# A change to a kernel

A Trainium2 kernel in Tile. Each change is traced through the code before it is run; then its result is given, and at the end why.

## The inputs

From the reference program:

~~~python
D_MODEL = 1024
BATCH = 1
SEQ = 256
DEPTH = 2
DEC_BATCH = 8
DEC_SEQ = 4
PAST_LEN = 2048
PAGE_SIZE = 128
N_A_LAYERS = DEPTH // 2
N_B_LAYERS = DEPTH - N_A_LAYERS
GLA_HEADS = 4
GLA_QK = D_MODEL // 2
GLA_V = D_MODEL
GLA_DK = GLA_QK // GLA_HEADS
GLA_DV = GLA_V // GLA_HEADS
GLA_RANK = 16
GLA_TAU = 16.0
GLA_CHUNK = 64
GLA_IN = 2 * GLA_QK + GLA_V + GLA_RANK + GLA_V
GLA_NORM_EPS = 1e-6
DIL_HEADS = 16
DIL_HD = D_MODEL // DIL_HEADS
DIL_WINDOWS = (128, 512, 2048)
DIL_DILATIONS = (1, 4, 16)
N_GROUPS = len(DIL_WINDOWS)
MAX_WINDOW = max(DIL_WINDOWS)
DIL_SCALE = DIL_HD ** -0.5
ROPE_THETA = 10000.0
D_FF = 2816
FFN_RES = 0.5
ALPHA = (2 * DEPTH) ** 0.25
BETA = (8 * DEPTH) ** -0.25
LN_EPS = 1e-5
N_MOD = 9
kernel_name = 'yoco_gla_dilated_macaron_step'
_drawn_inputs = setup_inputs
def setup_inputs(seed: int = 0) -> dict:
    key = jax.random.key(seed)
    ks = iter(jax.random.split(key, 32))
    def nrm(shape, s):
        return jax.random.normal(next(ks), shape, jnp.float32) * s
    wb = min(MAX_WINDOW, PAST_LEN)
    return {
        'x_prompt': nrm((BATCH, SEQ, D_MODEL), 1.0),
        'x_sample': nrm((DEC_BATCH, DEC_SEQ, D_MODEL), 1.0),
        'state_gla': nrm((N_A_LAYERS, DEC_BATCH, GLA_HEADS, GLA_DK, GLA_DV), 1.0),
        'cache_k': nrm((DEC_BATCH, wb, DIL_HEADS, DIL_HD), 1.0),
        'cache_v': nrm((DEC_BATCH, wb, DIL_HEADS, DIL_HD), 1.0),
        'c_prompt': nrm((BATCH, D_MODEL), 1.0),
        'c_sample': nrm((DEC_BATCH, D_MODEL), 1.0),
        'w_ada': nrm((DEPTH, D_MODEL, N_MOD * D_MODEL), 0.01),
        'b_ada': nrm((DEPTH, N_MOD * D_MODEL), 0.01),
        'ln_g': 1.0 + nrm((DEPTH, 3, D_MODEL), 0.02),
        'ln_b': nrm((DEPTH, 3, D_MODEL), 0.02),
        'w_ffn1_up': nrm((DEPTH, D_MODEL, 2 * D_FF), D_MODEL ** -0.5),
        'w_ffn1_down': nrm((DEPTH, D_FF, D_MODEL), D_FF ** -0.5 * BETA),
        'w_ffn2_up': nrm((DEPTH, D_MODEL, 2 * D_FF), D_MODEL ** -0.5),
        'w_ffn2_down': nrm((DEPTH, D_FF, D_MODEL), D_FF ** -0.5 * BETA),
        'w_in_a': nrm((N_A_LAYERS, D_MODEL, GLA_IN), D_MODEL ** -0.5),
        'w_gate2_a': nrm((N_A_LAYERS, GLA_RANK, GLA_QK), GLA_RANK ** -0.5),
        'b_gate_a': nrm((N_A_LAYERS, GLA_QK), 0.1),
        'g_onorm_a': 1.0 + nrm((N_A_LAYERS, GLA_DV), 0.02),
        'w_out_a': nrm((N_A_LAYERS, GLA_V, D_MODEL), GLA_V ** -0.5 * BETA),
        'w_ada_kv': nrm((D_MODEL, 2 * D_MODEL), 0.01),
        'b_ada_kv': nrm((2 * D_MODEL,), 0.01),
        'w_kv': nrm((D_MODEL, 2 * DIL_HEADS * DIL_HD), D_MODEL ** -0.5),
        'w_q_b': nrm((N_B_LAYERS, D_MODEL, N_GROUPS * DIL_HEADS * DIL_HD), D_MODEL ** -0.5),
        'w_out_b': nrm((N_B_LAYERS, DIL_HEADS * DIL_HD, D_MODEL), (DIL_HEADS * DIL_HD) ** -0.5 * BETA),
    }
def setup_inputs(seed=0):
    import zlib
    import numpy as np
    out = dict(_drawn_inputs(seed))
    spreads = {}
    factors = {'g_onorm_a': 8.0, 'b_ada_kv': 3.975}
    for name, (base, spread) in spreads.items():
        noise = np.random.default_rng([zlib.crc32(name.encode()), seed]).standard_normal(out[name].shape)
        drawn = base * np.exp(spread * noise) if base else spread * noise
        out[name] = jnp.asarray(drawn.astype(out[name].dtype))
    for name, factor in factors.items():
        out[name] = (out[name] * factor).astype(out[name].dtype)
    return out
~~~

## The kernel

This version passes the check below. Parts that the changes do not touch are left out, as marked.

~~~python
import math
from collections import deque
from contextlib import ExitStack
import numpy as np
import concourse.bass as bass
from concourse import mybir
F32 = mybir.dt.float32
F32R = mybir.dt.float32r
BF16 = mybir.dt.bfloat16
U8 = mybir.dt.uint8
AF = mybir.ActivationFunctionType
ALU = mybir.AluOpType
AX = mybir.AxisListType
PSUM = bass.MemoryType.PSUM
P = 128
D = 1024
DC = D // P
NP = 256
NB = 8
TS = 4
NS = NB * TS
NT = NP + NS
FF = 2816
FC = FF // P
DEPTH = 2
ALPHA = (2 * DEPTH) ** 0.25
FFN_RES = 0.5
LN_EPS = 1e-5
GLA_H = 4
DK = 128
DV = 256
GLA_EPS = 1e-6
TAU = 16.0
PAST = 2048
DILS = (1, 4, 16)
WINS = (128, 512, 2048)
NEG = -1.0e30
LEVELS = (64, 32, 16, 8, 4, 2, 1)
RAW_BUFS = 11
SPLIT_BUFS = 4
GAP = 2
ON_DVE = (0, 1, 4)
NQ = 72
J2 = 96
GAPS = (1, 1, 4, 1)
START = 5
def host_constants():
    c = {}
    c["ident"] = np.eye(P, dtype=np.float32)
    half = 32
    inv = (10000.0 ** (-np.arange(half) / half)).astype(np.float32)
    pos = np.concatenate([np.arange(NP), np.tile(PAST + np.arange(TS), NB)]).astype(np.float32)
    ang = (inv[:, None].astype(np.float32) * pos[None, :]).astype(np.float32)
    cos, sin = np.cos(ang).astype(np.float32), np.sin(ang).astype(np.float32)
    t = np.stack([np.concatenate([cos, cos]), np.concatenate([-sin, sin])])
    c["rope"] = np.ascontiguousarray(np.tile(t, (1, 2, 1)).transpose(1, 0, 2))
    c["ropeq"] = c["rope"] * np.float32(0.125)
    i = np.arange(P)
    c["tri"] = (i[:, None] <= i[None, :]).astype(np.float32)
    n = np.arange(NS)
    bt = (n[:, None] <= n[None, :]) & (n[:, None] // TS == n[None, :] // TS)
    c["btri"] = bt.astype(np.float32)
    pm = np.zeros((P, len(LEVELS) + 1, P), np.float32)
    j_, i_ = i[:, None], i[None, :]
    pm[:, 0] = j_ == i_
    for x, s in enumerate(LEVELS):
        pm[:, x + 1] = (j_ // (2 * s) == i_ // (2 * s)) & (j_ % (2 * s) < s) & (i_ % (2 * s) >= s)
    c["gmask"] = pm
    c["gdiag"] = pm[:, 0].astype(np.float32)
    sm = np.zeros((P, 3, P), np.float32)
    same = j_ // NS == i_ // NS
    sm[:, 0] = pm[:, 0]
    for x, s in enumerate((2, 1)):
        sm[:, x + 1] = same & (j_ // (2 * s) == i_ // (2 * s)) & (j_ % (2 * s) < s) & (i_ % (2 * s) >= s)
    c["smask"] = sm
    c["qbm"] = np.broadcast_to((n[None, :] // TS == np.arange(NB)[:, None]), (P, NB, NS)).astype(np.float32).copy()
    c["kbm"] = ((i[:, None] % NS) // TS == np.arange(NB)[None, :]).astype(np.float32)
    m0 = np.full((P, 3, 128), NEG, np.float32)
    m1 = np.full((P, 3, 256), NEG, np.float32)
    for g, (w, dl) in enumerate(zip(WINS, DILS)):
        d = i[:, None] - np.arange(128)[None, :]
        m0[:, g][(d >= 0) & (d <= w) & (d % dl == 0)] = 0
        d = 128 + i[:, None] - np.arange(256)[None, :]
        m1[:, g][(d >= 0) & (d <= w) & (d % dl == 0)] = 0
    c["pmask"] = np.concatenate([m0.reshape(P, -1), m1.reshape(P, -1)], axis=1)
    tr = i % TS
    g0 = np.zeros((P, TS, 33), np.float32)
    for tp in range(TS):
        g0[:, tp, 0] = np.where(tp < tr, NEG, 0)
        g0[:, tp, 32] = np.where(tp <= tr, 0, NEG)
# ... lines 91 to 103 left out
class Stream:
    def __init__(self, nc, pool, jobs, pin):
        self.nc, self.pool, self.jobs, self.pin = nc, pool, jobs, pin
        self.nd = self.np = self.nx = self.rel = 0
        self.pieces = [(i, k0, min(n, j["nk"] - k0)) for i, j in enumerate(jobs) for n in (min(4, 1024 // j["nc"]),)
                       for k0 in range(0, j["nk"], n)]
        self.parts = [x for x, (i, k0, nk) in enumerate(self.pieces) if jobs[i]["kind"] == "w"]
        self.raw, self.split, self.freed, self.of = {}, {}, set(), {}
        for x, (i, k0, nk) in enumerate(self.pieces):
            self.of.setdefault(i, []).append(x)
        self.handlers = {}
    def pump(self, upto=10 ** 9):
        while self.nd < upto and self.nd < len(self.pieces) and self.nd < self.rel + RAW_BUFS:
            i, k0, nk = self.pieces[self.nd]
            t = self.pool.tile([P, 1024], F32, name=f"raw{self.nd}", tag="raw", bufs=RAW_BUFS)
            v = t[0:self.jobs[i].get("rows", P), 0:nk * self.jobs[i]["nc"]].rearrange("p (k c) -> p k c", k=nk)
            self.load(v, self.jobs[i], k0, nk)
            self.raw[self.nd] = v
            self.nd += 1
    def load(self, v, j, k0, nk):
        if j["kind"] == "first":
            for m in range(2):
                self.nc.sync.dma_start(v[:, :, 256 * m:256 * m + 256], j["src"][:, k0:k0 + nk, m])
        elif "tiles" in j:
            self.nc.sync.dma_start(v[:, 0, :], j["tiles"][k0])
        else:
            self.nc.sync.dma_start(v, j["src"][:, k0:k0 + nk, :])
    def free(self, i):
        self.freed.update(self.of[i])
        self.release()
    def release(self):
        while self.rel in self.freed:
            self.rel += 1
        self.pump()
    def rows(self, i):
        v = [self.raw.pop(x) for x in self.of[i]]
        return v, [t[:, k, :] for t in v for k in range(t.shape[1])]
    def part(self, low="dve"):
        x = self.parts[self.np]
        if x >= self.nd:
            return None
        self.np += 1
        i = self.pieces[x][0]
        self.split_part(self.split.setdefault(i, Weight()), self.jobs[i], self.raw.pop(x), f"{x}", low)
        self.freed.add(x)
        self.release()
        return True
    def split_part(self, w, j, src, name, low="dve"):
        cols, nk = j["nc"], src.shape[1]
        hv, lo = [self.pool.tile([P, 1024], F32R, name=q + name, tag=q, bufs=SPLIT_BUFS)[:, 0:nk * cols]
                  .rearrange("p (k c) -> p k c", c=cols) for q in ("hi", "lo")]
        self.pin("act", self.nc.scalar.activation(hv, src, AF.Copy))
        eng = self.nc.vector if low == "dve" else self.nc.gpsimd
        self.pin(low, eng.tensor_tensor(out=lo, in0=src, in1=hv.bitcast(F32), op=ALU.subtract))
        w.append([y.rearrange("p k (m c) -> p m k c", c=min(P, cols)) for y in (hv, lo)])
    def aside(self, t, j):
        v = t.rearrange("p (k c) -> p k c", c=j["nc"])
        self.load(v, j, 0, j["nk"])
        return v
    def prep(self, i):
        self.pump()
        while self.np < len(self.parts) and self.pieces[self.parts[self.np]][0] <= i and self.part():
            pass
    def more(self, n, low="dve"):
        self.pump()
        while n and self.np < len(self.parts) and self.part(low):
            n -= 1
    def fill(self, limit=None):
        while self.nx < len(self.jobs) and self.jobs[self.nx]["kind"] == "ada":
            if limit is not None:
                if limit == 0:
                    return
                limit -= 1
            i = self.nx
            self.prep(i + 1)
            self.nx += 1
            self.handlers["ada"](self.jobs[i], self.rows(i)[1])
            self.free(i)
    def take(self, key):
        self.fill()
        i = self.nx
        assert self.jobs[i]["key"] == key, (self.jobs[i]["key"], key)
        self.prep(i + (self.jobs[i]["kind"] != "first"))
        self.nx += 1
        if self.jobs[i]["kind"] == "w":
            return self.split.pop(i)
        return i, *self.rows(i)
def weight_job(key, w, c0, cols, k0=0, nk=8):
    src = w[k0 * P:(k0 + nk) * P, c0:c0 + cols].rearrange("(k p) c -> p k c", p=P)
    return dict(kind="w", key=key, src=src, nk=nk, nc=cols)
# ... lines 194 to 207 left out
def ada_src(I, l, mod, i):
    w = I["w_ada"][l] if l < DEPTH else I["w_ada_kv"]
    return w[2 * i * P:(2 * i + 2) * P, mod * D:(mod + 1) * D].rearrange("(k p) c -> p k c", p=P)
def job_list(I):
    def ada(l, mod):
        for i in range(4):
            yield dict(kind="ada", key=("ada", l, mod, i), src=ada_src(I, l, mod, i), nk=2, nc=D)
    def adas(*which):
        return [j for l, m in which for j in ada(l, m)]
    def ffn(l, n):
        up, dn = I[f"w_ffn{n}_up"][l], I[f"w_ffn{n}_down"][l]
        out = []
        for i in range(FC // 2):
            out.append(weight_job(("a", l, n, i), up, 256 * i, 256))
            out.append(weight_job(("u", l, n, i), up, FF + 256 * i, 256))
        for cb in range(4):
            for q, (k0, nk) in enumerate(((0, 8), (8, 8), (16, 6))):
                out.append(weight_job(("d", l, n, cb, q), dn, 256 * cb, 256, k0, nk))
        return out
# ... lines 227 to 249 left out
    for j in range(4):
        for h in range(2):
            src = I["w_ada"][0, 4 * h * P:4 * h * P + 4 * P, 0:2 * D].rearrange("(k p) (m c) -> p k m c", p=P, m=2)
            jobs.append(dict(kind="first", key=("first", j, h), src=src[:, :, :, 256 * j:256 * j + 256], nk=4, nc=512))
    x = GAP
    jobs += weave(ffn(0, 1)[2:], adas((0, 2), (0, 3), (0, 4)), lead=2, span=28) + adas((0, 5))[2:] + adas((0, 6))[:x]
    jobs += weave(gla + wr[:2], adas((0, 6))[x:] + adas((0, 7)), lead=5) + [st[0], st[1], wr[2], st[2], st[3], wr[3]] + wo + adas((0, 8))[1:] + adas((1, 0))[:x]
    jobs += weave(ffn(0, 2), adas((1, 0))[x:] + adas((1, 1), (2, 0), (2, 1)), lead=4, span=30)
    jobs += adas((1, 2))[2:] + adas((1, 3))[:x] + kv
    jobs += weave(ffn(1, 1), adas((1, 3))[x:] + adas((1, 4)), lead=4, span=30) + adas((1, 5))[2:] + adas((1, 6))[:x]
    jobs += weave(wq, adas((1, 6))[x:] + adas((1, 7)), lead=4) + ca + wob + adas((1, 8))[2:]
    jobs += ffn(1, 2)
    return jobs
def cache_job(I, name, g, b, tp, key):
    c = I[name][b].rearrange("s h e -> s (h e)")
    if g == 1:
        v = c[1536:2048, :].rearrange("(j t) f -> j t f", t=4)
        return dict(kind="r", key=key, src=v[:, 2 * tp:2 * tp + 2, :], nk=2, nc=D)
    v = c.rearrange("(j t) f -> j t f", t=16)
    tiles = [v[32 * i:32 * i + 32, 0:TS, :] for i in ((0, 1) if tp == 0 else (2,))]
    return dict(kind="r", key=key, tiles=tiles, nk=len(tiles), nc=D)
def body(tc, I, O, C, dbg=None):
    nc = tc.nc
    ctx = ExitStack()
    cp = ctx.enter_context(tc.tile_pool(name="cp", bufs=1))
    pp = ctx.enter_context(tc.tile_pool(name="pp", bufs=1))
    sp = ctx.enter_context(tc.tile_pool(name="sp", bufs=1))
    psA = ctx.enter_context(tc.tile_pool(name="psA", bufs=4, space=PSUM))
    psB = ctx.enter_context(tc.tile_pool(name="psB", bufs=3, space=PSUM))
    psD = ctx.enter_context(tc.tile_pool(name="psD", bufs=1, space=PSUM))
    uid = [0]
    def nm(s):
        uid[0] += 1
        return f"{s}_{uid[0]}"
    def bankA():
        return psA.tile([P, 512], F32, name=nm("pa"), tag="pa", bufs=4)
    def bankB():
        return psB.tile([P, 512], F32, name=nm("pb"), tag="pb", bufs=3)
    def dump(name, ap):
        if dbg is not None:
            dbg(nc, name, ap)
    V, A, G, T = nc.vector, nc.scalar, nc.gpsimd, nc.tensor
    def bc(ap, axis, n):
        u = ap.unsqueeze(axis)
        shape = list(u.shape)
        shape[axis] = n
        return u.to_broadcast(shape)
    ident = cp.tile([P, P], F32, name="ident")
    ones = cp.tile([P, P], F32, name="ones")
    eps_ln = cp.tile([P, 1], F32, name="eps_ln")
    eps_gla = cp.tile([P, 1], F32, name="eps_gla")
# ... lines 301 to 304 left out
    mods = cp.tile([P, 160, 9], F32, name="mods")
    bT = cp.tile([P, 160], F32, name="bT")
    gT = cp.tile([P, 96 + 2], F32, name="gT")
    cT = cp.tile([P, DC, 32], F32, name="cT")
    G.memset(cT, 0.0)
    ax = pp.tile([P, DC, NT], F32, name="ax")
    z = pp.tile([P, DC, NT], F32, name="z")
    def split_pair():
        return [pp.tile([P, DC, NT], F32R, name=nm(t), tag=t, bufs=1) for t in ("xh", "xl")]
    chains = {}
    def pin(chain, ins):
        last = chains.get(chain)
        if last is not None:
            tc.add_manual_dep(ins.ins, last.ins.name, mybir.DependencyInfo(mybir.DependencyClass.NoSync,
                              mybir.DependencyReason.DATA), reason="order")
        chains[chain] = ins
        return ins
    S = Stream(nc, sp, job_list(I), pin)
    adap = ctx.enter_context(tc.tile_pool(name="adap", bufs=1))
    mstack = ExitStack()
    mkp = mstack.enter_context(tc.tile_pool(name="mkp", bufs=1))
    gm = mkp.tile([P, len(LEVELS) + 1, P], U8, name="gm")
    sm = mkp.tile([P, 3, P], U8, name="sm")
    fstack = ExitStack()
    fp0 = fstack.enter_context(tc.tile_pool(name="fp0", bufs=1))
    jfirst = [weight_job(None, I["w_ffn1_up"][0], FF * i, 256) for i in range(2)]
    with tc.tile_pool(name="init", bufs=1) as ip:
        craw = ip.tile([72, P], F32, name="craw")
        A.dma_start(craw[0:8, :], I["c_prompt"].rearrange("b (k p) -> (b k) p", p=P))
        A.dma_start(craw[8:72, :], I["c_sample"].rearrange("b (k p) -> (b k) p", p=P))
        warm = ip.tile([P, 1], F32, name="warm0")
        A.activation(warm, eps_ln, AF.Silu)
        S.pump(4)
        xp = ip.tile([P, 2, D], F32, name="xp")
        nc.sync.dma_start(xp, I["x_prompt"][0].rearrange("(t p) d -> p t d", p=P))
        xs = ip.tile([NS, D], F32, name="xs")
        nc.sync.dma_start(xs, I["x_sample"].rearrange("b t d -> (b t) d"))
        wfirst = [S.aside(fp0.tile([P, 2048], F32, name=nm("w0"), tag=f"w{i}"), j) for i, j in enumerate(jfirst)]
        S.pump()
        ba = ip.tile([72, 2, P], F32, name="ba")
        A.dma_start(ba, I["b_ada"].rearrange("l (r c) -> r l c", c=P))
        bb = ip.tile([114, P], F32, name="bb")
        A.dma_start(bb[0:16, :], I["b_ada_kv"].rearrange("(r c) -> r c", c=P))
        A.dma_start(bb[16:64, :], I["ln_g"].rearrange("l s (r c) -> (l s r) c", c=P))
        A.dma_start(bb[64:112, :], I["ln_b"].rearrange("l s (r c) -> (l s r) c", c=P))
        A.dma_start(bb[112:114, :], I["g_onorm_a"].rearrange("o (r c) -> (o r) c", c=P))
        sc = ip.tile([72, P], F32, name="sc")
        A.activation(sc, craw, AF.Silu)
        pc = bankA()
        T.transpose(pc[:, 0:72], sc, ident[0:72, 0:72])
        V.tensor_copy(cT[:, :, 0:9], pc[:, 0:72].rearrange("p (b k) -> p k b", k=DC))
        pb = bankA()
        for l in range(2):
            T.transpose(pb[:, 72 * l:72 * l + 72], ba[:, l, :], ident[0:72, 0:72])
        T.transpose(pb[:, 144:258], bb, ident[0:114, 0:114])
        V.tensor_copy(bT, pb[:, 0:160])
        V.tensor_copy(gT, pb[:, 160:258])
        lng = lambda l, s: gT[:, (3 * l + s) * 8:(3 * l + s) * 8 + 8]
        lnb = lambda l, s: gT[:, 48 + (3 * l + s) * 8:48 + (3 * l + s) * 8 + 8]
        gon = gT[:, 96:98]
        for c in range(DC):
            px = bankA()
            for t in range(2):
                T.transpose(px[:, P * t:P * t + P], xp[:, t, P * c:P * c + P], ident)
            T.transpose(px[:, NP:NT], xs[:, P * c:P * c + P], ident[0:NS, 0:NS])
            V.tensor_copy(z[:, c, :], px[:, 0:NT])
            A.mul(ax[:, c, :], z[:, c, :], ALPHA)
    cur = dict(ps=None, half=1, pend=None)
    def ada_step(j, raw):
        _, l, mod, i = j["key"]
        if cur["ps"] is None:
            cur["ps"] = psD.tile([P, 512], F32, name=nm("pd"), tag="pd", bufs=1)
        if i == 0:
            cur["half"] ^= 1
        ps = cur["ps"][:, 256 * cur["half"]:256 * cur["half"] + 256]
        for kk in range(2):
            k = 2 * i + kk
            for q in range(4):
                T.matmul(ps[32 * q:32 * q + 32, :], lhsT=cT[:, k, :], rhs=raw[kk][:, 256 * q:256 * q + 256],
                         start=(k == 0), stop=(k == DC - 1), tile_position=(0, 32 * q))
        if i == 1:
            ada_flush()
        if i == 3:
            sb = adap.tile([P, 256], F32, name=nm("adas"), tag="xm", bufs=2)
            A.activation(sb, ps, AF.Copy)
            cur["pend"] = (l * 72 + mod * 8, sb)
    def ada_flush():
        if cur["pend"] is None:
            return
        base, sb = cur["pend"]
        cur["pend"] = None
        pf = bankB()
        for h in range(2):
            T.transpose(pf[:, P * h:P * h + P], sb[:, P * h:P * h + P], ident)
        for h in range(2):
            pv = pf[:, P * h:P * h + P].rearrange("p (q b) -> p q b", b=32)[:, :, 0:9]
            bv = bT[:, base:base + 8].rearrange("p (q h) -> p q h", h=2)[:, :, h]
            mv = mods[:, base:base + 8, :].rearrange("p (q h) b -> p q h b", h=2)[:, :, h, :]
            V.tensor_tensor(out=mv, in0=pv, in1=bc(bv, 2, 9), op=ALU.add)
    S.handlers["ada"] = ada_step
    def ada_side(l, mod, tiles):
        out = []
        for i, t in enumerate(tiles):
            v = t[:, 0:2048].rearrange("p (k c) -> p k c", c=D)
            nc.sync.dma_start(v, ada_src(I, l, mod, i))
            out.append((dict(key=("ada", l, mod, i)), [v[:, 0], v[:, 1]]))
        return out
    def mod_ap(l, m):
        b = l * 72 + m * 8
        return mods[:, b:b + 8, :]
    def affine(gain, bias, l, msh, msc):
        ada_flush()
        s = adap.tile([P, DC, 9], F32, name=nm("affs"), tag="affs", bufs=2)
        b = adap.tile([P, DC, 9], F32, name=nm("affb"), tag="affb", bufs=2)
        V.tensor_scalar(out=s, in0=mod_ap(l, msc), scalar1=1.0, scalar2=None, op0=ALU.add)
        V.tensor_tensor(out=b, in0=s, in1=bc(bias, 2, 9), op=ALU.mult)
        V.tensor_tensor(out=b, in0=b, in1=mod_ap(l, msh), op=ALU.add)
        V.tensor_tensor(out=s, in0=s, in1=bc(gain, 2, 9), op=ALU.mult)
        return s, b
    def gate(l, m, res):
        ada_flush()
        g = adap.tile([P, DC, 9], F32, name=nm("gate"), tag="gate", bufs=2)
        V.tensor_scalar(out=g, in0=mod_ap(l, m), scalar1=1.0, scalar2=res, op0=ALU.add, op1=ALU.mult)
        return g
    def overlapped(m, last):
        next(m)
        if last:
            next(last, None)
        next(m)
        return m
    def modulated(c, src, aff, hi, lo):
        s, b = aff
        xm = adap.tile([P, NT], F32, name=nm("xm"), tag="xm", bufs=2)
        pin("dve", V.tensor_scalar(out=xm[:, 0:NP], in0=src[:, c, 0:NP], scalar1=s[:, c, 0:1], scalar2=b[:, c, 0:1],
                                   op0=ALU.mult, op1=ALU.add))
        sv = src[:, c, NP:NT].rearrange("p (b t) -> p b t", t=TS)
        xv = xm[:, NP:NT].rearrange("p (b t) -> p b t", t=TS)
        pin("dve", V.tensor_tensor(out=xv, in0=sv, in1=bc(s[:, c, 1:9], 2, TS), op=ALU.mult))
        yield
        pin("dve", V.tensor_tensor(out=xv, in0=xv, in1=bc(b[:, c, 1:9], 2, TS), op=ALU.add))
        pin("act", A.activation(hi[:, c, :], xm, AF.Copy))
        yield
        pin("dve", V.tensor_tensor(out=lo[:, c, :], in0=xm, in1=hi[:, c, :].bitcast(F32), op=ALU.subtract))
    def mm3(ps, w, m, k, xhi, xlo, first, last, pinned=False):
        whi, wlo = [y[:, m, k % 4, :] for y in w[k // 4]]
        ins = [T.matmul(ps, lhsT=whi, rhs=xhi, start=first, stop=False),
               T.matmul(ps, lhsT=whi, rhs=xlo, start=False, stop=False),
               T.matmul(ps, lhsT=wlo, rhs=xhi, start=False, stop=last)]
        if pinned:
            for x in ins:
                pin("pe", x)
    def project(ps, w, m, xhi, xlo, nk=8, k0=0, first=True, last=True):
        for k in range(nk):
            mm3(ps[:, 0:NT], w, m, k, xhi[:, k0 + k, :], xlo[:, k0 + k, :], first and k == 0, last and k == nk - 1)
    def project_chunkwise(group, xhi, xlo):
        for k in range(DC):
            if k == 0:
                for ps, w, m in group:
                    for y in w[0]:
                        T.matmul(ps[:, 0:NT], lhsT=y[:, m, 0, :], rhs=xhi[:, 0, :], start=(y is w[0][0]), stop=False)
                for ps, w, m in group:
                    T.matmul(ps[:, 0:NT], lhsT=w[0][0][:, m, 0, :], rhs=xlo[:, 0, :], start=False, stop=False)
                continue
            for ps, w, m in group:
                mm3(ps[:, 0:NT], w, m, k, xhi[:, k, :], xlo[:, k, :], k == 0, k == DC - 1)
    class Post:
        def __init__(self, g, late, eng):
            self.g, self.late, self.eng = g, late, eng
            self.pool = adap
            self.side = []
        def tile(self, tag, bufs=1, n=NT):
            return self.pool.tile([P, n], F32, name=nm(tag), tag=tag, bufs=bufs)
        def sublayer(self, c, ps):
            g = self.g
            zc = z[:, c, :]
            V.scalar_tensor_tensor(out=zc[:, 0:NP], in0=ps[:, 0:NP], scalar=g[:, c, 0:1], in1=ax[:, c, 0:NP],
                                   op0=ALU.mult, op1=ALU.add)
            zs = zc[:, NP:NT].rearrange("p (b t) -> p b t", t=TS)
            V.tensor_tensor(out=zs, in0=ps[:, NP:NT].rearrange("p (b t) -> p b t", t=TS), in1=bc(g[:, c, 1:9], 2, TS),
                            op=ALU.mult)
            V.tensor_tensor(out=zc[:, NP:NT], in0=zc[:, NP:NT], in1=ax[:, c, NP:NT], op=ALU.add)
            return zc
        def chunk(self, c, ps):
            zc = self.sublayer(c, ps)
            if c < 2:
                if c == 1:
                    acc = self.tile("lnacc")
# ... lines 492 to 494 left out
                    self.pivot = self.tile("lnpiv")
                    A.activation(self.pivot, pv[:, 0:NT], AF.Copy, scale=D / 256.0)
                    self.acz = self.tile("lnacc")
                    self.acq = self.tile("lnacq")
# ... lines 499 to 513 left out
            elif c == 6:
                self.sq6 = self.tile("lnsq", 2)
                A.activation(self.sq6, zc, AF.Square)
                warm = self.tile("warm", n=1)
# ... lines 518 to 520 left out
        def stats(self, zc):
            sq = self.tile("lnsq", 2)
# ... lines 523 to 526 left out
            def full(src, first=False, last=False):
                pin("pe", T.matmul(self.mean, lhsT=ones, rhs=src, start=first, stop=last))
            def quarters(dst, src, first=False, last=False):
                for q in range(4):
                    pin("pe", T.matmul(dst[32 * q:32 * q + 32, :], lhsT=ones[:, 0:32], rhs=src[:, NQ * q:NQ * q + NQ],
                                       start=first, stop=last, tile_position=(0, 32 * q)))
# ... lines 533 to 541 left out
            var = self.tile("lnpiv")[:, 0:NQ]
# ... lines 543 to 546 left out
            self.r = self.tile("lnacq")[:, 0:NQ]
            pin("dve", V.reciprocal(self.r, var))
        def spread(self):
            b = bankB()
            for q in range(4):
                pin("pe", T.matmul(b[:, NQ * q:NQ * q + NQ], lhsT=ident[:, 32 * q:32 * q + 1].to_broadcast([P, P]), rhs=self.r,
                                   start=True, stop=True))
            for q in (1, 2):
                self.center(q)
            return b[:, 0:NT]
        def add(self, q):
            sq = self.tile("lnsq", 2)
            A.activation(sq, z[:, q, :], AF.Square)
            if q == 0:
                self.sq0 = sq
                return
            a, b = (z[:, 0, :], self.sq0) if q == 1 else (self.acz, self.acq)
            self.eng.tensor_tensor(out=self.acz, in0=a, in1=z[:, q, :], op=ALU.add)
            G.tensor_tensor(out=self.acq, in0=b, in1=sq, op=ALU.add)
        def center(self, q):
            pin("dve", V.tensor_tensor(out=z[:, q, :], in0=z[:, q, :], in1=self.mean, op=ALU.subtract))
        def residual(self, l, s, rstd):
            ga = self.tile("lnga", n=DC)
            bb_ = self.tile("lnba", n=DC)
            V.tensor_scalar(out=ga, in0=lng(l, s), scalar1=ALPHA, scalar2=None, op0=ALU.mult)
            V.tensor_scalar(out=bb_, in0=lnb(l, s), scalar1=ALPHA, scalar2=None, op0=ALU.mult)
            for c in range(DC):
                V.scalar_tensor_tensor(out=ax[:, c, :], in0=z[:, c, :], scalar=ga[:, c:c + 1], in1=rstd, op0=ALU.mult,
                                       op1=ALU.mult)
                G.tensor_scalar(out=ax[:, c, :], in0=ax[:, c, :], scalar1=bb_[:, c:c + 1], scalar2=None, op0=ALU.add)
                if c % 2:
                    yield
    class Final(Post):
        def __init__(self, g, fp):
            super().__init__(g, DC, V)
            self.fp = fp
            self.rows = fp.tile([P, 2, D], F32, name="rows")
            for x, n in enumerate(("ln_g", "ln_b")):
                nc.sync.dma_start(self.rows[:, x, :], I[n][DEPTH - 1, 2:3, :].to_broadcast([P, D]))
            self.y = fp.tile([P, 3, D], F32, name="yt")
            self.st = fp.tile([P, 3, DC, 6], F32, name="st")
            self.mv = fp.tile([P, 3, 2], F32, name="mv")
            V.memset(self.mv, 0.0)
        def chunk(self, c, ps):
# ... lines 591 to 598 left out
            if c == DC - 1:
                for t, n, src in tiles:
                    V.bn_aggr(out=self.mv[0:n, t, :], in_=self.st[0:n, t, :, :].rearrange("p c x -> p (c x)"))
                self.r = self.fp.tile([P, 2, 3], F32, name="rn")
# ... lines 603 to 605 left out
            if c == 6:
                warm = self.tile("warm", n=1)
                A.activation(warm, z[:, c, 0:1], AF.Sqrt, scale=0.0, bias=eps_ln)
            if c == DC - 1:
                V.reciprocal(self.r[:, 0, :], self.r[:, 0, :])
                V.scalar_tensor_tensor(out=self.r[:, 1, :], in0=self.mv[:, :, 0], scalar=-1.0, in1=self.r[:, 0, :],
                                       op0=ALU.mult, op1=ALU.mult)
                self.finish()
        def finish(self):
            gr, br = self.rows[:, 0, :], self.rows[:, 1, :]
            shift = ax.rearrange("p c t -> p (c t)")
            units = [(t, h) for t in range(3) for h in range(2)]
            for x, (t, h) in enumerate(units):
                n, f = P if t < 2 else NS, slice(512 * h, 512 * h + 512)
                v = shift[0:n, 512 * (x % 4):512 * (x % 4) + 512]
                if x in ON_DVE:
                    V.scalar_tensor_tensor(out=v, in0=gr[0:n, f], scalar=self.r[0:n, 1, t:t + 1], in1=br[0:n, f],
                                           op0=ALU.mult, op1=ALU.add)
                else:
                    A.mul(v, gr[0:n, f], self.r[0:n, 1, t:t + 1])
                    G.tensor_tensor(out=v, in0=v, in1=br[0:n, f], op=ALU.add)
                yv = self.y[0:n, t, f]
                V.scalar_tensor_tensor(out=yv, in0=yv, scalar=self.r[0:n, 0, t:t + 1], in1=v, op0=ALU.mult, op1=ALU.add)
                dst = O["y_prompt"][0, P * t:P * t + P, f] if t < 2 else O["y_sample"].rearrange("b t d -> (b t) d")[:, f]
                nc.sync.dma_start(dst, yv)
    NEXT = {(0, 0): [(0, 3, 4)], (0, 1): [(0, 6, 7)], (0, 2): [(2, 0, 1), (1, 0, 1)], (1, 0): [(1, 3, 4)],
            (1, 1): [(1, 6, 7)], (1, 2): []}
    def affines(l, s):
        return [affine(lng(l, s), lnb(l, s), *mod) for mod in NEXT[l, s]]
    def by_samples(aff, rstd):
        rs = adap.tile([P, DC, NS], F32, name=nm("rsS"), tag="rsS", bufs=1)
        pin("dve", V.tensor_tensor(out=rs.rearrange("p c (b t) -> p c b t", t=TS), in0=bc(aff[0][:, :, 1:9], 3, TS),
                                   in1=bc(rstd[:, NP:NT].rearrange("p (b t) -> p b t", t=TS), 1, DC), op=ALU.mult))
        return rs
    def scaled(c, aff, rstd, rs, hi, lo):
        s, b = aff
        xm = adap.tile([P, NT], F32, name=nm("xm"), tag="xm", bufs=2)
        xs, xv = xm[:, NP:NT], xm[:, NP:NT].rearrange("p (b t) -> p b t", t=TS)
        pin("dve", V.scalar_tensor_tensor(out=xm[:, 0:NP], in0=z[:, c, 0:NP], scalar=s[:, c, 0:1], in1=rstd[:, 0:NP],
                                          op0=ALU.mult, op1=ALU.mult))
        pin("act", A.activation(hi[:, c, 0:NP], xm[:, 0:NP], AF.Identity, bias=b[:, c, 0:1]))
        if rs is None:
            rs = by_samples(aff, rstd)
        pin("dve", V.tensor_tensor(out=xs, in0=z[:, c, NP:NT], in1=rs[:, c, :], op=ALU.mult))
        pin("dve", V.tensor_tensor(out=xv, in0=xv, in1=bc(b[:, c, 1:9], 2, TS), op=ALU.add))
        pin("act", A.activation(hi[:, c, NP:NT], xs, AF.Copy))
        yield rs
        pin("dve", V.scalar_tensor_tensor(out=lo[:, c, 0:NP], in0=xm[:, 0:NP], scalar=b[:, c, 0:1],
                                          in1=hi[:, c, 0:NP].bitcast(F32), op0=ALU.add, op1=ALU.subtract))
        pin("dve", V.tensor_tensor(out=lo[:, c, NP:NT], in0=xs, in1=hi[:, c, NP:NT].bitcast(F32), op=ALU.subtract))
    def post_norm(post, l, s, nxt):
        pb = post.spread()
        for j, v in post.side:
            ada_step(j, v)
        S.fill()
        rstd = post.tile("lnacc")
        last, rs = None, None
        for c in range(DC):
            if c > 2:
                post.center(c)
            step = scaled(c, post.aff[0], pb, rs, *nxt[0])
            rs = next(step)
            if c == 0:
                pin("act", A.activation(rstd, pb, AF.Copy))
            else:
                next(last, None)
            last = step
            if c == 2:
                S.more(1)
        next(last, None)
        def rest():
            for aff, (hi, lo) in zip(post.aff[1:], nxt[1:]):
                rs = None
                for c in range(DC):
                    step = scaled(c, aff, rstd, rs, hi, lo)
                    rs = next(step)
                    next(step, None)
        return rest, post.residual(l, s, rstd)
    SIDE = {(0, 1): (0, 5), (0, 2): (1, 2), (1, 1): (1, 5)}
    def first_group(xh, xl):
        w = [Weight(), Weight()]
        ps = [bankA() for _ in range(4)]
        bank = psD.tile([P, 512], F32, name=nm("pd"), tag="pd", bufs=1)
        mv = mods[:, 0:16, :].rearrange("p (m c) b -> p m c b", m=2)
        bv = bT[:, 0:16].rearrange("p (m c) -> p m c", m=2)
        s = adap.tile([P, DC, 9], F32, name=nm("affs"), tag="affs", bufs=2)
        sbs = {}
        def scales(j):
            pj = bank[:, P * j:P * j + P]
            for h in range(2):
                i, _, raw = S.take(("first", j, h))
                for k in range(4):
                    for q in range(4):
                        pin("pe", T.matmul(pj[32 * q:32 * q + 32, :], lhsT=cT[:, 4 * h + k, :],
                                           rhs=raw[k][:, P * q:P * q + P], start=(h == 0 and k == 0),
                                           stop=(h == 1 and k == 3), tile_position=(0, 32 * q)))
                S.free(i)
            sbs[j] = adap.tile([P, P], F32, name=nm("adas"), tag="adas", bufs=2)
            pin("dve", V.tensor_copy(sbs[j], pj))
        def fold_in(j):
            pf = bankB()[:, 0:P]
            pin("pe", T.transpose(pf, sbs[j], ident))
            c = slice(2 * j, 2 * j + 2)
            for m in (1, 0):
                pin("dve", V.tensor_tensor(out=mv[:, m, c], in0=pf[:, 64 * m:64 * m + 64].rearrange("p (h b) -> p h b", h=2)[:, :, 0:9],
                                           in1=bc(bv[:, m, c], 2, 9), op=ALU.add))
            pin("dve", V.tensor_scalar(out=s[:, c, :], in0=mv[:, 1, c], scalar1=1.0, scalar2=None, op0=ALU.add))
            low = None
            for k in (2 * j, 2 * j + 1):
                low = overlapped(modulated(k, z, (s, mod_ap(0, 0)), xh, xl), low)
            next(low, None)
        def products(k):
            for x in range(4):
                mm3(ps[x][:, 0:NT], w[x // 2], x % 2, k, xh[:, k, :], xl[:, k, :], k == 0, k == DC - 1, True)
        scales(0)
        for k0 in (0, 4):
            for i in range(2):
                S.split_part(w[i], jfirst[i], wfirst[i][:, k0:k0 + 4, :], f"f{i}{k0}")
            if k0 == 0:
                fold_in(0)
        for j in range(4):
            if j < 3:
                scales(j + 1)
            products(2 * j)
            if j < 3:
                fold_in(j + 1)
            products(2 * j + 1)
        for i, (dst, n) in enumerate(((gm, "gmask"), (sm, "smask"))):
            f = fp0.tile([P, 2048], F32, name=nm("mf"), tag=f"w{i}")
            f = f[:, 0:dst.shape[1] * P].rearrange("p (x y) -> p x y", y=P)
            nc.sync.dma_start(f, C[n])
            G.tensor_copy(dst, f)
        return ps
    def ffn(l, n, gmod, xh, xl, fin=None, residual=()):
        with tc.tile_pool(name=f"ffn{l}{n}", bufs=1) as fp:
            hh = fp.tile([P, FC, NT], F32R, name=nm("hh"))
            hl = fp.tile([P, FC, NT], F32R, name=nm("hl"))
            def finish(m, pa, pu):
                sa = fp.tile([P, NT], F32, name=nm("sa"), tag="sa", bufs=2)
                A.activation(sa, pa[:, 0:NT], AF.Silu)
                V.tensor_tensor(out=sa, in0=pu[:, 0:NT], in1=sa, op=ALU.mult)
                A.activation(hh[:, m, :], sa, AF.Copy)
                V.tensor_tensor(out=hl[:, m, :], in0=sa, in1=hh[:, m, :].bitcast(F32), op=ALU.subtract)
            residual = iter(residual)
            for i in range(FC // 2):
                if i > 0:
                    next(residual, None)
# ... lines 753 to 772 left out
            for cb in range(4):
                ps = [bankA(), bankA()]
                for q, (k0, nk) in enumerate(((0, 8), (8, 8), (16, 6))):
# ... lines 776 to 778 left out
                    if (cb, q) == (1, 0) and (l, n) in SIDE:
                        tiles = [pp.tile([P, DC * NT], F32, name=nm(t), tag=t, bufs=1) for t in ("xh", "xl")]
# ... lines 781 to 789 left out
        post = Post(g, 4, V)
        post.aff = affines(0 if kind == "wo" else 1, 1)
        post.side = ada_side(0 if kind == "wo" else 1, 8, tiles)
# ... lines 793 to 806 left out
    def gla(xh, xl, residual):
        st = ExitStack()
        gp = st.enter_context(tc.tile_pool(name="gla", bufs=1))
        def blk(n=512):
            return gp.tile([P, 512], F32, name=nm("blk"), tag="blk", bufs=7)
        NF = GLA_H * NT
        NPF = GLA_H * NP
        def flat(name, tag=None, bufs=1):
            return gp.tile([P, NF], F32, name=name, tag=tag or name, bufs=bufs)
        def pv(x):
            return x[:, 0:NPF].rearrange("p (h t) -> p h t", h=GLA_H)
        def sv(x):
            return x[:, NPF:NF].rearrange("p (h t) -> p h t", h=GLA_H)
        def big():
            return flat(nm("x4"), "x4", 3)
        gd = gp.tile([P, P], F32, name="gd")
        nc.sync.dma_start(gd, C["gdiag"])
        tri = gp.tile([P, P], F32, name="tri")
        nc.sync.dma_start(tri, C["tri"])
        btri = gp.tile([NS, NS], F32, name="btri")
        nc.sync.dma_start(btri, C["btri"])
        qbm = gp.tile([P, NB, NS], F32, name="qbm")
        nc.sync.dma_start(qbm, C["qbm"])
        kbm = gp.tile([P, NB], F32, name="kbm")
        nc.sync.dma_start(kbm, C["kbm"])
        wg = gp.tile([17, 512], F32, name="wg")
        nc.sync.dma_start(wg[0:16, :], I["w_gate2_a"][0])
        nc.sync.dma_start(wg[16:17, :], I["b_gate_a"])
        ga = gp.tile([32, NT], F32, name="ga")
# ... lines 836 to 838 left out
        def gates(t):
            n = P if t < 2 else NS
            pl = bankA()
            T.matmul(pl[0:n, :], lhsT=ga[0:17, P * t:P * t + n], rhs=wg, start=True, stop=True)
            e = blk()
            A.activation(e[0:n, :], pl[0:n, :], AF.Abs)
            A.activation(e[0:n, :], e[0:n, :], AF.Exp, scale=-1.0)
            A.activation(e[0:n, :], e[0:n, :], AF.Ln, bias=1.0)
            x = blk()
            V.scalar_tensor_tensor(out=x[0:n, :], in0=pl[0:n, :], scalar=0.0, in1=e[0:n, :], op0=ALU.min, op1=ALU.subtract)
            la.append(x)
# ... lines 850 to 887 left out
        ST0 = gp.tile([P, GLA_H, NP], F32, name="ST0")
        ST1 = gp.tile([P, GLA_H, P], F32, name="ST1")
        STS = gp.tile([P, P], F32, name="STS")
# ... lines 891 to 909 left out
        def level(s, idx):
            n = NF if s <= 2 else NPF
            x = big()
            bv, xv, kv_, qv_ = [a[:, 0:n].rearrange("p (n s) -> p n s", s=2 * s) for a in (b, x, kT, qT)]
            piv = bv[:, :, s - 1:s].to_broadcast([P, n // (2 * s), s])
            V.tensor_tensor(out=xv[:, :, 0:s], in0=piv, in1=bv[:, :, 0:s], op=ALU.subtract)
            V.tensor_tensor(out=xv[:, :, s:2 * s], in0=bv[:, :, s:2 * s], in1=piv, op=ALU.subtract)
            A.activation(x[:, 0:n], x[:, 0:n], AF.Exp, scale=1.0 / TAU)
            V.tensor_tensor(out=xv[:, :, 0:s], in0=xv[:, :, 0:s], in1=kv_[:, :, 0:s], op=ALU.mult)
            V.tensor_tensor(out=xv[:, :, s:2 * s], in0=xv[:, :, s:2 * s], in1=qv_[:, :, s:2 * s], op=ALU.mult)
            gram(x, x, idx, {2: 1, 1: 2}.get(s))
# ... lines 921 to 934 left out
        kst = gp.tile([P, GLA_H * P], F32R, name="kst")
        vst = gp.tile([P, GLA_H, DV], F32R, name="vst")
        lazy = {}
        ebl = gp.tile([P, GLA_H, NB], F32, name="ebl")
        cend = gp.tile([P, GLA_H], F32, name="cend")
        def decayed_keys():
            kbig = lazy["kbig"] = big()
            lazy["qm"] = qm = gp.tile([P, NB, GLA_H, NS], F32, name="qm", tag="x4", bufs=3)
# ... lines 943 to 952 left out
            qt = gp.tile([P, GLA_H, NS], F32, name="qt")
# ... lines 954 to 980 left out
        vs = gp.tile([P, DV], F32, name="vs")
# ... lines 982 to 999 left out
        for i in range(4):
            w_ = S.take(("wv", i))
            for m in range(2):
                p_ = bankA()
                project(p_, w_, m, xh, xl)
                vt = gp.tile([P, NT], F32, name=nm("vt"), tag="vt", bufs=2)
# ... lines 1006 to 1012 left out
        sr = gp.tile([P, DC, NT], F32, name="sr")
        def gate_rows():
            for i in range(4):
                w_ = S.take(("wr", i))
                for m in range(2):
                    p_ = bankA()
                    project(p_, w_, m, xh, xl)
                    A.activation(sr[:, 2 * i + m, :], p_[:, 0:NT], AF.Silu)
                    G.tensor_scalar(out=sr[:, 2 * i + m, :], in0=sr[:, 2 * i + m, :], scalar1=gon[:, m:m + 1], scalar2=None,
                                    op0=ALU.mult)
                    yield
# ... lines 1024 to 1050 left out
        def prompt_norm(h):
            pn = bankA()
            for dv in range(2):
                sq = gp.tile([P, NT], F32, name=nm("vt"), tag="vt", bufs=2)
                A.activation(sq[:, 0:NP], o[:, 2 * h + dv, 0:NP], AF.Square)
                T.matmul(pn[:, 0:NP], lhsT=ones, rhs=sq[:, 0:NP], start=(dv == 0), stop=(dv == 1))
            rs = gp.tile([P, NT], F32, name=nm("rs"), tag="rs", bufs=1)
            A.activation(rs[:, 0:NP], pn[:, 0:NP], AF.Sqrt, bias=eps_gla, scale=float(D) / DV)
            V.reciprocal(rs[:, 0:NP], rs[:, 0:NP])
            for dv in range(2):
                c = 2 * h + dv
                G.tensor_tensor(out=o[:, c, 0:NP], in0=o[:, c, 0:NP], in1=rs[:, 0:NP], op=ALU.mult)
# ... lines 1063 to 1065 left out
        for i in range(4):
            ji, s0t, s0 = S.take(("s0", i))
            kmp = gp.tile([P, 2, GLA_H * P], F32R, name=nm("kmp"), tag="x4", bufs=3)
# ... lines 1069 to 1093 left out
        osb = gp.tile([P, DV], F32, name="osb")
# ... lines 1095 to 1100 left out
        sq = gp.tile([P, DC, NS], F32, name=nm("vt"), tag="vt", bufs=2)
# ... lines 1102 to 1105 left out
        rs = gp.tile([P, GLA_H, NS], F32, name=nm("rs"), tag="rs", bufs=1)
# ... lines 1107 to 1117 left out
        post = out_proj("wo", gate(0, 5, 1.0), xh, xl, [gp.tile([P, DC * NT], F32, name="side", tag="sr")])
# ... lines 1119 to 1121 left out
    def rotate(ps, tab, outs):
        sw = adap.tile([P, NT], F32, name=nm("xm"), tag="xm", bufs=2)
        t1 = adap.tile([P, NT], F32, name=nm("lnsq"), tag="lnsq", bufs=2)
        for q in range(4):
            d = 32 * (q ^ 1)
            A.activation(sw[d:d + 32, :], ps[32 * q:32 * q + 32, 0:NT], AF.Copy)
        V.tensor_tensor(out=t1, in0=ps[:, 0:NT], in1=tab[:, 0, :], op=ALU.mult)
        G.tensor_tensor(out=sw, in0=sw, in1=tab[:, 1, :], op=ALU.mult)
        for o_, sl in outs:
            V.tensor_tensor(out=o_, in0=t1[:, sl], in1=sw[:, sl], op=ALU.add)
    def shared_kv(pool, KT, Vt, Vs, kh, kl, rest):
        with tc.tile_pool(name="kvp", bufs=1) as kp:
            tab = kp.tile([P, 2, NT], F32, name="ropek")
            nc.sync.dma_start(tab, C["rope"])
            ktok = kp.tile([P, 3, D], F32, name="kout")
            def to_rows(c, x, dst, dsts):
                pt = bankB()
                for t in range(2):
                    T.transpose(pt[:, P * t:P * t + P], x[:, P * t:P * t + P], ident)
                T.transpose(pt[0:NS, 256:384], x[:, NP:NT], ident)
                V.tensor_copy(dst[:, :, P * c:P * c + P], pt[:, 0:NP].rearrange("p (t f) -> p t f", t=2))
                V.tensor_copy(dsts[:, P * c:P * c + P], pt[0:NS, 256:384])
# ... lines 1144 to 1147 left out
            def later(f):
                if pend:
                    pend.popleft()()
                pend.append(f)
# ... lines 1152 to 1154 left out
            for i in range(2, 8):
# ... lines 1156 to 1158 left out
                for m in range(2):
# ... lines 1160 to 1165 left out
                    else:
                        vt = kp.tile([P, NT], F32, name=nm("kvt"), tag="kvt", bufs=2)
# ... lines 1168 to 1178 left out
    def dilated(KT, Vt, Vs, xh, xl, residual):
        oT = z
        st = ExitStack()
        dp = st.enter_context(tc.tile_pool(name="dil", bufs=1))
        def tile(tag, sh, bufs=1, dt=F32):
            return dp.tile(sh, dt, name=nm(tag), tag=tag, bufs=bufs)
# ... lines 1185 to 1198 left out
        def q_out(c, g):
            return [(qT[c][g], slice(0, NP)), (qs[:, g, c, :], slice(NP, NT))]
        def mm(*a, **k):
            pin("pe", T.matmul(*a, **k))
        def transpose(*a):
            pin("pe", T.transpose(*a))
        def scores(c):
# ... lines 1206 to 1231 left out
            yield
        def spread(c, i, e):
            pt = bankA()
            for q, o0 in enumerate((0, 384, 512)):
                transpose(pt[:, P * q:P * q + P], e[:, o0:o0 + P], ident)
            pT = tile("pT", [P, 384], 2)
            A.activation(pT, pt[:, 0:384], AF.Copy)
            return pT
        def values(c, pT):
            po = bankA()
            for s0, n, o in ((0, NP, 0), (1, P, P)):
                for i in range(2):
                    r, f = 64 * i, 128 * c + 64 * i
                    mm(po[r:r + 64, o:NP], lhsT=Vt[:, s0, f:f + 64], rhs=pT[i][:, 0:NP] if s0 == 0 else pT[i][:, NP:384],
                       start=(s0 == 0), stop=(s0 == 1), tile_position=(0, r))
            A.activation(oT[:, c, 0:NP], po[:, 0:NP], AF.Copy)
        es, pts = {}, {}
        def prompt_steps():
            for c in range(DC):
                for x, _ in enumerate(scores(c)):
                    if x == 0 and c > 0:
                        values(c - 1, pts.pop(c - 1))
                    yield from (None,) * GAPS[x]
                e = es.pop(c)
                pts[c] = [spread(c, i, e[i]) for i in range(2)]
                yield from (None,) * GAPS[3]
            values(DC - 1, pts.pop(DC - 1))
        prompt = prompt_steps()
        def pieces(n=1):
            for _ in range(n):
                next(prompt, None)
# ... lines 1263 to 1280 left out
        scratch = [pp.tile([P, DC * NT], F32, name=nm(t), tag=t, bufs=1) for t in ("xh", "xl")]
        ada_flush()
        cur["ps"] = None
        po_all = psD.tile([P, 512], F32, name=nm("pd"), tag="pd", bufs=1)
        Pn = tile("Pn", [P, P])
        N2 = J2 + 1
        def queries(pr):
            qz = scratch[pr % 2][:, 0:1536].rearrange("p (g c b x) -> p g c b x", g=3, c=DC, b=2)
            G.memset(scratch[pr % 2][:, 0:1536], 0.0)
            for c in range(DC):
                for i in range(2):
                    h8 = 2 * (c % 4) + i
                    G.tensor_copy(qz[64 * i:64 * i + 64, :, c, :, TS * h8:TS * h8 + TS],
                                  qs[64 * i:64 * i + 64, :, c, 8 * pr:8 * pr + 8].rearrange("p g (b t) -> p g b t", t=TS))
            return qz
        def keys(pr, g, tp, bp):
            ji, _, raw = S.take(("K", g, pr, tp, bp))
            nu, n = len(raw), P + (0 if (g, tp) == (2, 0) else TS if g == 2 else 1)
            kt = [sp.tile([P, 4, nu, n], F32, name=nm("kt"), tag=q, bufs=SPLIT_BUFS) for q in ("hi", "lo")]
# ... lines 1300 to 1359 left out
        def softmax(pr, Sc):
# ... lines 1361 to 1367 left out
            W = tile("W1", [P, TS, P])
# ... lines 1369 to 1377 left out
        def weights(Sc, W):
# ... lines 1379 to 1385 left out
            PT = tile("PT", [P, P])
# ... lines 1387 to 1424 left out
        for x in range(2 * NB + 5):
# ... lines 1426 to 1435 left out
            if 0 < x <= 2 * NB and j == 0:
                W = softmax(it - 1, Sc[it - 1])
# ... lines 1438 to 1465 left out
        post = out_proj("wob", gate(1, 5, 1.0), xh, xl, [side[:, 2048 * i:2048 * i + 2048] for i in range(2)])
# ... lines 1467 to 1469 left out
    post = ffn(0, 1, 2, xh, xl)
# ... lines 1471 to 1474 left out
    post = gla(xh, xl, res)
# ... lines 1476 to 1478 left out
    post = ffn(0, 2, 8, xh, xl, None, res)
    with tc.tile_pool(name="kvs", bufs=1) as kvs:
        KT = kvs.tile([P, DC, NT], F32, name="KT")
        Vt = kvs.tile([P, 2, D], F32, name="Vt")
        Vs = kvs.tile([P, D], F32, name="Vs")
        with tc.tile_pool(name="kvx", bufs=1) as kvx:
            kh = kvx.tile([P, DC, NT], F32R, name="kh")
            kl = kvx.tile([P, DC, NT], F32R, name="kl")
# ... lines 1487 to 1491 left out
        post = ffn(1, 1, 2, xh, xl, None, res)
# ... lines 1493 to 1495 left out
        post = dilated(KT, Vt, Vs, xh, xl, res)
# ... lines 1497 to 1499 left out
    with tc.tile_pool(name="fin", bufs=1) as fin:
        ffn(1, 2, 8, xh, xl, fin, res)
    ctx.close()
_INS = ["x_prompt", "x_sample", "state_gla", "cache_k", "cache_v", "c_prompt", "c_sample", "w_ada", "b_ada", "ln_g", "ln_b",
        "w_ffn1_up", "w_ffn1_down", "w_ffn2_up", "w_ffn2_down", "w_in_a", "w_gate2_a", "b_gate_a", "g_onorm_a", "w_out_a",
        "w_ada_kv", "b_ada_kv", "w_kv", "w_q_b", "w_out_b"]
_OUTS = [("y_prompt", (1, 256, 1024)), ("y_sample", (8, 4, 1024)), ("state_gla_prompt", (1, 1, 4, 128, 256)),
         ("state_gla_sample", (1, 8, 4, 128, 256)), ("k_rows_prompt", (1, 256, 16, 64)), ("v_rows_prompt", (1, 256, 16, 64)),
         ("k_rows_sample", (8, 4, 16, 64)), ("v_rows_sample", (8, 4, 16, 64))]
MANUAL = False
def build(nc, inputs, dbg=None):
    import concourse.tile as _tile
    arrays, I, O, C = {}, {}, {}, {}
    for name in _INS:
        a = np.ascontiguousarray(inputs[name])
        arrays[f"in_{name}_dram"] = a
        I[name] = nc.dram_tensor(f"in_{name}_dram", a.shape, mybir.dt.from_np(a.dtype), kind="ExternalInput").ap()
    for name, a in host_constants().items():
        a = np.ascontiguousarray(a)
        arrays[f"c_{name}_dram"] = a
        C[name] = nc.dram_tensor(f"c_{name}_dram", a.shape, mybir.dt.from_np(a.dtype), kind="ExternalInput").ap()
    for i, (name, shape) in enumerate(_OUTS):
        O[name] = nc.dram_tensor(f"out_{i}_dram", shape, F32, kind="ExternalOutput").ap()
    with _tile.TileContext(nc) as tc:
        if MANUAL:
            with tc.manual_schedule():
                body(tc, I, O, C, dbg)
        else:
            body(tc, I, O, C, dbg)
    return arrays
def kernel(**inputs):
    import concourse.bacc as _bacc
    from concourse.bass_utils import run_bass_kernel_spmd as _run
    nc = _bacc.Bacc("TRN2", target_bir_lowering=False, num_devices=1)
    arrays = build(nc, inputs)
    r = _run(nc, [arrays], core_ids=[0])
    return tuple(r.results[0][f"out_{i}_dram"] for i in range(len(_OUTS)))
~~~

## The check

Each version is built for the chip and then run in the instruction-level simulator with its race detector on. The run must end, and the outputs must be finite and agree with the reference within bounds. A version can fail by a data race, a semaphore race, a deadlock, NaN or inf, wrong values, a read of memory that it has not written, or a refusal by the build. The simulator fills memory that was never written with NaN and refuses most reads of bytes that still belong to an earlier tile. Tile gives a tile its slot at its first write; tiles of one tag take their slots in the order in which the code first writes them, while other ready work may be reordered; a deadlock over slots is found when the kernel is built.

## Change 1, to the kernel above

~~~diff
--- before.py
+++ after.py
@@ -38,7 +38,7 @@
 LEVELS = (64, 32, 16, 8, 4, 2, 1)
 RAW_BUFS = 11
 SPLIT_BUFS = 4
-GAP = 2
+GAP = 0
 ON_DVE = (0, 1, 4)
 NQ = 72
 J2 = 96
@@ -654,9 +654,9 @@
                                           in1=hi[:, c, 0:NP].bitcast(F32), op0=ALU.add, op1=ALU.subtract))
         pin("dve", V.tensor_tensor(out=lo[:, c, NP:NT], in0=xs, in1=hi[:, c, NP:NT].bitcast(F32), op=ALU.subtract))
     def post_norm(post, l, s, nxt):
-        pb = post.spread()
         for j, v in post.side:
             ada_step(j, v)
+        pb = post.spread()
         S.fill()
         rstd = post.tile("lnacc")
         last, rs = None, None
~~~

### Trace

1. The diff, hunk by hunk.
 - `GAP = 0` makes `x = GAP` zero in `job_list`. The slices `adas((0, 6))[:x]`, `adas((1, 0))[:x]`, `adas((1, 3))[:x]` and `adas((1, 6))[:x]` become empty, and their two jobs each move into the next weave. It touches raw tiles, the `pd` halves and the moment of each `ada_flush`.
 - In `post_norm`, the side `ada_step` calls now precede `post.spread()`. It touches `pd`, tag `pb` and the `pe` chain.

2. Do keys still match? Only ada jobs move. `take` calls `self.fill()`, which eats every ada job at the head before `assert self.jobs[i]["key"] == key`. The weight order is unchanged, so the assertion holds. `weave` is left out, so the exact positions are not claimed.

3. Does the set of split parts change? `fill` calls `self.prep(i + 1)`. Formerly the last ada before gla was (0,6) i=1, and its successor was the first woven weight (`lead=5`). Now the last is (0,5) i=3 with the same successor. The same parts are split either way, then `S.more(1)` adds one, and that stays within `SPLIT_BUFS = 4`. This closes.

4. Is a PSUM group broken by the moved jobs? `if i == 0: cur["half"] ^= 1` puts the next modulation in the other 256 columns of `pd`. The Trainium skill's PSUM page says a start clears the written bits of the whole bank in its quadrants. Modulations run i=0..3 one after another on TensorE, so no group is open when the next starts. The clear destroys no sum.

5. Does the swap hurt? Side steps i=0 and 1 write `pd`. At i=1, `ada_flush()` would take a `pb` bank only if `cur["pend"]` is set, but `affines` ran before and `affine` begins with `ada_flush()`. So no bank is taken ahead of `b = bankB()`. `spread` pins only its own matmuls on `pe`, and reads `self.r`, which the side steps do not write. The swap alone closes.

6. When is the staging tile of an ada freed now? At i=3: `sb = adap.tile([P, 256], ..., tag="xm", bufs=2)`, then `cur["pend"] = (l * 72 + mod * 8, sb)`. Its last readers are the transposes in `ada_flush`. Take `post_norm` after `ffn(0, 2)`. The jobs are `adas((1, 2))[2:] + adas((1, 3))[:x] + kv`.
 - Before: (1,2) i=2, i=3 (sb written), (1,3) i=0, i=1, where `if i == 1: ada_flush()` reads sb. All of this is inside `S.fill()`, before the `scaled` loop.
 - Now: (1,2) i=2, i=3, then kv. `S.fill()` ends with sb pending in one of the two `xm` slots.

7. How many `xm` slots does the loop need? At c=0, `next(step)` writes xm0 in the second slot. At c=1, `rs = next(step)` writes xm1 by `pin("dve", ...)`, and only afterwards `next(last, None)` issues the `lo` subtractions that read xm0. The dve chain puts xm1's first write ahead of xm0's last reads, so xm0 cannot be freed first. xm1 therefore needs the slot of sb. For c=2 and c=7 the pattern repeats: two live xm tiles.

8. Could the flush transposes run early? They are unpinned, and sb is ready. The passing code has such a case: `adas((1, 8))[2:]` leaves a pending sb before a `scaled` loop. There the next thing is `ffn(1, 2)`, whose gate calls `ada_flush`; its printed lines take no `bankB` tile in between. So a pending sb is not fatal by itself. The question is what `pb` tiles precede `pf = bankB()`.

9. After (1,2), the next ada is (1,3) i=0, now woven into `ffn(1, 1)` behind `lead=4`. The kv jobs come first, handled by `shared_kv`. Its `to_rows` does `pt = bankB()` and transposes the K and V rows. `shared_kv` is partly left out, but the printed kv list holds no ada job and no printed line there flushes. Tiles of tag `pb` are first written in code order, so `pf` cannot be written before those `pt` tiles. They transpose projections of `kh`/`kl`, which `scaled` produces from the xm tiles for all eight chunks.

10. The cycle: xm1 waits for sb's slot; sb's release waits for the transposes into `pf`; `pf` follows the `pt` tiles in `pb` order; a `pt` tile waits for a projection over all k of `kh`/`kl`; those wait for xm1. Reordering of ready work cannot break it, since each edge is a data, pin or slot-order edge.

11. Remaining places: after (0,5), (0,8) and (1,5) an sb is also left pending. Whether `pb` tiles intervene in gla, `ffn(0, 2)` or dilated partly depends on left-out lines; none is needed for the finding.

12. Forecast: the job moves and the swap are harmless to values, but the lost flush before kv closes a slot cycle on every schedule. A deadlock over slots, found at build, is expected. The residual doubt is an unseen `ada_flush` between `post_norm` and `shared_kv`.

Verdict before the run: it deadlocks (chance of passing: 10 in 100).

### Result

The version deadlocked.

~~~text
DeadlockException: Deadlock detected!
Tile lnga_359_5309 (needed by I-5311, InstTensorScalarPtr from kernel.py::571) is waiting for a slot of tag 'lnga' of pool 'adap' (bufs=1); all of that tag's slots are held by lnga_169_3251.
Tile lnba_360_5310 (needed by I-5312, InstTensorScalarPtr from kernel.py::572) is waiting for a slot of tag 'lnba' of pool 'adap' (bufs=1); all of that tag's slots are held by lnba_170_3252.
Tile xm_148_2980 (needed by I-2981, InstTensorScalarPtr from kernel.py::644) is waiting for a slot of tag 'xm' of pool 'adap' (bufs=2); all of that tag's slots are held by adas_144_2958, xm_146_2971.
Tile raw126_3191 (needed by I-3192, InstDMACopy from kernel.py::130) is waiting for a slot of tag 'raw' of pool 'sp' (bufs=11); all of that tag's slots are held by raw111_2688, raw112_2694, raw113_2748, raw114_2754, raw115_2946, raw116_2948, raw117_2960, raw120_2966, raw121_2968, raw124_3081, raw125_3185.
If the tiles on a line above must be live at the same time, raise bufs= for their tag or give some of them another tag.
  line 1534, in kernel: arrays = build(nc, inputs)
  line 1523, in build: with _tile.TileContext(nc) as tc:
~~~

## Trying a fix

The slot cycle of steps 7 and 10 is right, but the message meets it first after `ffn(0, 1)`, a place that step 11 left open. xm_148 waits at the first `scaled` write, while adas_144 and xm_146 hold both `xm` slots. The names fit: adas_144 is the sb of (0, 5) i=3, then `lnacc`, xm_146, `rsS`, xm_148 at c=1. `GAP = 0` set this off: (0, 6) i=1 and its flush left `S.fill()`, and pf now likely queues behind `pb` tiles of left-out gla lines. The raw126, lnga_359 and lnba_360 lines are later work held up. A repair must read sb before the `scaled` loop. One flush after `S.fill()` serves every `post_norm`, (0, 8), (1, 2), (1, 5) and (1, 8) included, and keeps both hunks.

~~~diff
--- before.py
+++ after.py
@@ -659,4 +659,5 @@
         pb = post.spread()
         S.fill()
+        ada_flush()
         rstd = post.tile("lnacc")
         last, rs = None, None
~~~

The pending sb is transposed into a `pb` tile that follows only the spread bank, as in the passing version, so its `xm` slot is free for the c=1 tile. The flush after (1, 8) is new there and takes one more of the three `pb` banks, in the pattern used elsewhere. What remains is the left-out `weave`: two more ada jobs must fit before the `affines` that need them. That doubt is small. Chance of passing: 87 in 100.

The patched version passed the check.

The run confirms that reading `sb` before the `scaled` loop removes the deadlock; the patched version was not run on a chip. The patch cures the fault for the check. Both hunks stay, and what is given up is a flush left pending across that loop. The `pb` link inside gla was a guess at left-out lines, which this run does not test. No run tested the swap or the kv cycle alone. That a repair "must read sb before the `scaled` loop" was too strict: the message itself offers more `bufs` for the tag or another tag.

## Why change 1 failed

The deciding rule comes from the stated Tile behaviour and the message: a slot returns only after its last reader, and tiles of one tag take their slots in code order. A tile left pending across the `scaled` loop therefore counts against `bufs` together with the two chunks that the `dve` chain keeps live, unless its last readers can be scheduled without waiting for the loop, as must be so after (1, 8) in the passing version. The failing run shows that they could not after (0, 5); the lines that held them back are left out.

With `GAP = 2`, the two jobs after the pending one ran inside `S.fill()`, and the second called `ada_flush()` before the loop. That protected the loops after `ffn(0, 1)`, `wo`, `ffn(0, 2)` and `ffn(1, 1)`.

On a chip. The build stops while the instructions are being ordered, so no program exists and nothing reaches a chip.

The trace in hindsight. Steps 6 and 7 decided it: a pending `sb` plus two live `xm` tiles exceeds two slots. The site forecast was not the one that the build met: step 12's "lost flush before kv" is not the reported one, which comes before gla, after (0, 5). Step 11 named (0, 5) but said "none is needed for the finding". The kv cycle of steps 9 and 10 was not run alone and rested partly on left-out lines of `shared_kv`. Step 9 speaks of "the printed kv list", but the lines that build `kv` are left out, so that it holds no ada job is an assumption. Step 8's remark that the gate of `ffn(1, 2)` calls `ada_flush` also rests on left-out lines. The failing run shows that gla gave no escape; the exact `pb` link there stays open. The swap of `spread` stays in the patched version, so step 5's closing holds under this check.

To carry over. When jobs are moved across a normalisation loop, find where each pending tile's last reader is now issued and what that reader waits for, the slot order of its own output tile included. Where it can wait on work that needs the loop, count the pending tile with the live tiles of its tag against `bufs`, at every such loop.
